# A change to a kernel

A Trainium2 kernel in Tile. Each change is traced through the code before it is run; then its result is given, and at the end why.

## The inputs

From the reference program:

~~~python
D_MODEL = 1024
BATCH = 1
SEQ = 1024
DEPTH = 2
N_MIXERS = 2
N_A_LAYERS = (DEPTH + N_MIXERS - 1) // N_MIXERS
N_B_LAYERS = DEPTH // N_MIXERS
SSM_EXPAND = 2
D_INNER = SSM_EXPAND * D_MODEL
HEAD_DIM = 64
N_HEADS = D_INNER // HEAD_DIM
N_GROUPS = 4
HEADS_PER_GROUP = N_HEADS // N_GROUPS
D_STATE = 128
SSM_CONV = 4
CONV_DIM = D_INNER + 2 * N_GROUPS * D_STATE
D_IN_PROJ = 2 * D_INNER + 2 * N_GROUPS * D_STATE + N_HEADS
CHUNK = 128
DT_MIN = 0.001
DT_MAX = 0.1
CONV_KERNEL = 31
D_FF = -(-8 * D_MODEL // (3 * 256)) * 256
EPS = 1e-5
kernel_name = "hybrid_ssd_conformer_trunk"
_drawn_inputs = setup_inputs
def setup_inputs(seed: int = 0) -> dict:
    key = jax.random.key(seed)
    ks = iter(jax.random.split(key, 40))
    def nrm(shape, scale):
        return jax.random.normal(next(ks), shape, jnp.float32) * scale
    na, nb = N_A_LAYERS, N_B_LAYERS
    x = nrm((BATCH, SEQ, D_MODEL), 1.0)
    u = jax.random.uniform(next(ks), (na, N_HEADS), jnp.float32)
    dt0 = jnp.exp(u * (math.log(DT_MAX) - math.log(DT_MIN)) + math.log(DT_MIN))
    dt0 = jnp.maximum(dt0, 1e-4)
    ssm_dt_bias = dt0 + jnp.log(-jnp.expm1(-dt0))
    ssm_a_log = jnp.log(jax.random.uniform(next(ks), (na, N_HEADS), jnp.float32, 1.0, 16.0))
    return {
        "x": x,
        "ssm_norm": 1.0 + nrm((na, D_MODEL), 0.05),
        "ssm_w_in": nrm((na, D_MODEL, D_IN_PROJ), D_MODEL ** -0.5),
        "ssm_conv_w": nrm((na, SSM_CONV, CONV_DIM), SSM_CONV ** -0.5),
        "ssm_conv_b": nrm((na, CONV_DIM), 0.02),
        "ssm_dt_bias": ssm_dt_bias,
        "ssm_a_log": ssm_a_log,
        "ssm_d": 1.0 + nrm((na, N_HEADS), 0.1),
        "ssm_gate_norm": 1.0 + nrm((na, D_INNER), 0.05),
        "ssm_w_out": nrm((na, D_INNER, D_MODEL), D_INNER ** -0.5),
        "cv_norm": 1.0 + nrm((nb, D_MODEL), 0.05),
        "cv_w_pw1": nrm((nb, D_MODEL, 2 * D_MODEL), D_MODEL ** -0.5),
        "cv_b_pw1": nrm((nb, 2 * D_MODEL), 0.02),
        "cv_dw_w": nrm((nb, CONV_KERNEL, D_MODEL), CONV_KERNEL ** -0.5),
        "cv_dw_b": nrm((nb, D_MODEL), 0.02),
        "cv_ln_g": 1.0 + nrm((nb, D_MODEL), 0.05),
        "cv_ln_b": nrm((nb, D_MODEL), 0.02),
        "cv_w_pw2": nrm((nb, D_MODEL, D_MODEL), D_MODEL ** -0.5),
        "cv_b_pw2": nrm((nb, D_MODEL), 0.02),
        "ffn_norm": 1.0 + nrm((DEPTH, D_MODEL), 0.05),
        "ffn_w_gate": nrm((DEPTH, D_MODEL, D_FF), D_MODEL ** -0.5),
        "ffn_w_up": nrm((DEPTH, D_MODEL, D_FF), D_MODEL ** -0.5),
        "ffn_w_down": nrm((DEPTH, D_FF, D_MODEL), D_FF ** -0.5),
        "final_norm": 1.0 + nrm((D_MODEL,), 0.05),
    }
def setup_inputs(seed=0):
    import zlib
    import numpy as np
    out = dict(_drawn_inputs(seed))
    spreads = {}
    factors = {'cv_norm': 2.73, 'cv_b_pw1': 6.642, 'cv_dw_b': 11.923, 'cv_ln_b': 7.398, 'cv_b_pw2': 4.492}
    for name, (base, spread) in spreads.items():
        noise = np.random.default_rng([zlib.crc32(name.encode()), seed]).standard_normal(out[name].shape)
        drawn = base * np.exp(spread * noise) if base else spread * noise
        out[name] = __import__('jax').numpy.asarray(drawn.astype(out[name].dtype))
    for name, factor in factors.items():
        out[name] = (out[name] * factor).astype(out[name].dtype)
    return out
~~~

## The kernel

This version passes the check below.

~~~python
from collections import deque
from contextlib import ExitStack
import concourse.bass as bass
import concourse.tile as tile
from concourse import mybir
from concourse.masks import make_identity
F32 = mybir.dt.float32
F32R = mybir.dt.float32r
AF = mybir.ActivationFunctionType
ALU = mybir.AluOpType
AX = mybir.AxisListType
PSUM = bass.MemoryType.PSUM
P = 128
L = 1024
D = 1024
T = 512
KD = D // P
NG = 4
NZ = T // P
DFF = 2816
NF = DFF // P
EPS = 1e-5
_PAR = [("ssm_norm", 8), ("conv_w", 96), ("conv_b", 24), ("gate", 16), ("dskip", 16),
        ("cv_norm", 8), ("b_pw1", 16), ("dw_w", 248), ("dw_b", 8), ("ln_g", 8), ("ln_b", 8),
        ("b_pw2", 8), ("ffn_norm", 16), ("final", 8), ("a_log", 32), ("dt_bias", 1)]
PAR_OFF = {}
_o = 0
for _n, _w in _PAR:
    PAR_OFF[_n] = _o
    _o += _w
PAR_N = _o
NBIG = 15
NSMALL = 6
AHEAD = 1
class Slots:
    def __init__(self, pool, prefix, n, shape):
        self.pool, self.prefix, self.shape = pool, prefix, shape
        self.free = deque(range(n))
        self.own = {}
        self.cnt = 0
    def new(self, name, dt=F32):
        i = self.free.popleft()
        self.cnt += 1
        t = self.pool.tile(self.shape, dt, tag=f"{self.prefix}{i}", name=f"{name}_{self.prefix}{self.cnt}")
        self.own[id(t)] = (i, t)
        return t
    def drop(self, *ts):
        for t in ts:
            i, _ = self.own.pop(id(t))
            self.free.append(i)
class Unit:
    def __init__(self, run, load=None):
        self.run, self.load = run, load
def weave(main, fill):
    out, n, m, j = [], len(main), len(fill), 0
    for i, f in enumerate(main):
        out.append(f)
        want = (i + 1) * m // n
        out += fill[j:want]
        j = want
    return out
class Trunk:
    def __init__(self, ctx, tc, io):
        self.tc, self.nc, self.io = tc, tc.nc, io
        self.cp = ctx.enter_context(tc.tile_pool(name="cp", bufs=1))
        self.wp = ctx.enter_context(tc.tile_pool(name="wp", bufs=1))
        self.ps = ctx.enter_context(tc.tile_pool(name="ps", bufs=4, space=PSUM))
        self.big = Slots(self.cp, "b", NBIG, [P, 4, T])
        self.small = Slots(self.cp, "s", NSMALL, [P, T])
        self.n = 0
        self.flip = 0
    def nm(self, s):
        self.n += 1
        return f"{s}_{self.n}"
    def bank(self, tag):
        return self.ps.tile([P, T], F32, tag=tag, name=self.nm(tag))
    def bank2(self):
        self.flip ^= 1
        return self.bank("mm" if self.flip else "ss")
    def consts(self):
        nc, cp = self.nc, self.cp
        self.par = cp.tile([P, PAR_N], F32, name="par")
        nc.sync.dma_start(self.par, self.io["par"])
        self.ident = cp.tile([P, P], F32, name="ident")
        make_identity(nc, self.ident)
        self.ones = cp.tile([P, P], F32, name="ones")
        nc.gpsimd.memset(self.ones, 1.0)
        self.avg = cp.tile([P, P], F32, name="avg")
        nc.gpsimd.memset(self.avg, 1.0 / D)
        self.le = cp.tile([P, P], F32, name="le")
        nc.gpsimd.affine_select(out=self.le, in_=self.ones, pattern=[[1, P]], compare_op=ALU.is_ge,
                                fill=0.0, base=0, channel_multiplier=-1)
        self.gt = cp.tile([P, P], F32, name="gt")
        nc.gpsimd.affine_select(out=self.gt, in_=self.ones, pattern=[[-1, P]], compare_op=ALU.is_gt,
                                fill=0.0, base=0, channel_multiplier=1)
        self.gtr = cp.tile([P, P], F32R, name="gtr")
        nc.vector.tensor_copy(self.gtr, self.gt)
        self.sel = cp.tile([8, 8, 64], F32R, name="sel")
        tmp = self.small.new("selo")
        selo = tmp[:8].rearrange("h (q c) -> h q c", c=64)
        nc.gpsimd.memset(selo, 1.0)
        nc.gpsimd.affine_select(out=selo, in_=selo, pattern=[[1, 8], [0, 64]], compare_op=ALU.is_equal,
                                fill=0.0, base=0, channel_multiplier=-1)
        nc.vector.tensor_copy(self.sel, selo)
        self.small.drop(tmp)
        self.cw = cp.tile([P, 120], F32, name="cw")
        o = PAR_OFF["conv_w"]
        nc.vector.tensor_scalar(self.cw, self.par[:, o:o + 120], 0.5, None, op0=ALU.mult)
        self.spare = cp.tile([P, 1], F32, name="spare")
        nc.gpsimd.memset(self.spare, 1.0)
        self.gh = cp.tile([P, 16], F32, name="gh")
        o = PAR_OFF["gate"]
        nc.vector.tensor_scalar(self.gh, self.par[:, o:o + 16], 0.5, None, op0=ALU.mult)
    def pcol(self, name, i, n=1):
        o = PAR_OFF[name] + i
        return self.par[:, o:o + n]
    def split(self, hi, lo, src):
        self.nc.scalar.activation(hi, src, AF.Copy)
        self.nc.vector.tensor_tensor(lo, src, hi.bitcast(F32), ALU.subtract)
    def weight(self, src, kk, cols=P):
        nc = self.nc
        st = self.wp.tile([P, 8, P], F32, tag="wst", bufs=2, name=self.nm("wst"))
        stv = st.rearrange("p k c -> p (k c)")[:, :kk * cols].rearrange("p (k c) -> p k c", c=cols)
        nc.sync.dma_start(stv, src)
        out = []
        for k0 in range(0, kk, 4):
            n = min(4, kk - k0)
            hi = self.wp.tile([P, 4, P], F32R, tag="whi", bufs=4, name=self.nm("whi"))
            lo = self.wp.tile([P, 4, P], F32R, tag="wlo", bufs=4, name=self.nm("wlo"))
            self.split(hi[:, :n, :cols], lo[:, :n, :cols], stv[:, k0:k0 + n])
            out += [(hi[:, k, :cols], lo[:, k, :cols]) for k in range(n)]
        return out
    def gemm(self, acc, w, rhs):
        n, tot = 0, 3 * len(w)
        for (wh, wl), (xh, xl) in zip(w, rhs):
            for a, b in ((wl, xh), (wh, xl), (wh, xh)):
                self.nc.tensor.matmul(acc, a, b, start=n == 0, stop=n == tot - 1)
                n += 1
    def sq_add(self, key, x):
        nc = self.nc
        if key not in self.sums:
            self.sums[key] = self.small.new("ssum")
            nc.scalar.activation(self.sums[key], x, AF.Square)
            return
        s = self.sums[key]
        q = self.small.new("sq")
        nc.scalar.activation(q, x, AF.Square)
        nc.vector.tensor_tensor(s, s, q, ALU.add)
        self.small.drop(q)
    def sqrt_table(self):
        self.nc.scalar.activation(self.spare, self.spare, AF.Sqrt)
    def rstd_a(self, key, n, tag="ss"):
        nc = self.nc
        s = self.sums.pop(key)
        st = self.bank(tag)
        for z in range(NZ):
            nc.tensor.matmul(st[:, z:z + 1], s[:, z * P:(z + 1) * P], self.ones[:, :1], start=True, stop=True)
        self.small.drop(s)
        w = self.cp.tile([P, 16], F32, tag="stat", bufs=3, name=self.nm("stat"))
        v, r, t = w[:, 0:4], w[:, 4:8], w[:, 8:12]
        nc.vector.tensor_scalar(v, st[:, :4], 1.0 / n, EPS, op0=ALU.mult, op1=ALU.add)
        nc.scalar.activation(r, v, AF.Sqrt)
        nc.vector.reciprocal(r, r)
        nc.vector.tensor_tensor(t, r, r, ALU.mult)
        nc.vector.tensor_tensor(t, t, v, ALU.mult)
        nc.vector.tensor_scalar(t, t, -0.5, 1.5, op0=ALU.mult, op1=ALU.add)
        nc.vector.tensor_tensor(r, r, t, ALU.mult)
        dg = self.small.new("dg")
        d3 = dg.rearrange("p (z l) -> p z l", l=P)
        nc.vector.tensor_tensor(d3, self.ident.unsqueeze(1).to_broadcast([P, NZ, P]),
                                r.unsqueeze(2).to_broadcast([P, NZ, P]), ALU.mult)
        return dg
    def rstd_b(self, dg, tag="ss"):
        bc = self.bank(tag)
        self.nc.tensor.matmul(bc, self.ones, dg, start=True, stop=True)
        self.small.drop(dg)
        return bc
    def hv(self, b):
        return [self.h[b][d // 4][:, d % 4] for d in range(KD)]
    def norm_u(self, b, gname, g0=0, keep=None):
        nc = self.nc
        st = {}
        def first():
            st["dg"] = self.rstd_a(("h", b), D)
        def second():
            bc = self.rstd_b(st["dg"])
            if keep is not None:
                nc.scalar.activation(keep, bc, AF.Copy)
            if b in self.UB:
                self.big.drop(*self.UB.pop(b))
            bigs, u = [], []
            for d in range(KD):
                if d % 4 == 0:
                    bigs += [self.big.new("uhi", F32R), self.big.new("ulo", F32R)]
                hi, lo = bigs[-2][:, d % 4], bigs[-1][:, d % 4]
                t = self.small.new("un")
                nc.vector.scalar_tensor_tensor(t, self.hv(b)[d], self.pcol(gname, g0 + d), bc,
                                               op0=ALU.mult, op1=ALU.mult)
                self.split(hi, lo, t)
                self.small.drop(t)
                u.append((hi, lo))
            self.U[b], self.UB[b] = u, bigs
        return [Unit(first), Unit(second)]
    def raw_u(self, b, gname):
        nc = self.nc
        bigs, u = [], []
        for d in range(KD):
            if d % 4 == 0:
                bigs += [self.big.new("rhi", F32R), self.big.new("rlo", F32R)]
            hi, lo = bigs[-2][:, d % 4], bigs[-1][:, d % 4]
            x, g = self.hv(b)[d], self.pcol(gname, d)
            nc.scalar.activation(hi, x, AF.Copy, scale=g)
            nc.vector.scalar_tensor_tensor(lo, x, g, hi.bitcast(F32), op0=ALU.mult, op1=ALU.subtract)
            self.sq_add(("h", b), x)
            u.append((hi, lo))
        return u, bigs
    def drop_u(self, b):
        return Unit(lambda: self.big.drop(*self.UB.pop(b)))
    def load_x(self, b):
        for q in range(2):
            t = self.cp.tile([P, 4, T], F32, name=f"h{b}{q}")
            self.h[b].append(t)
            for j in range(4):
                self.nc.sync.dma_start(t[:, j], self.io["xT"][4 * q + j, :, b * T:(b + 1) * T])
    def x_sums(self, b):
        for x in self.hv(b):
            self.sq_add(("h", b), x)
    def mixer_setup(self):
        nc = self.nc
        b = self.big
        self.c_am = b.new("am", F32R)
        self.c_em = b.new("em")
        self.c_xd = b.new("xd")
        self.c_H = b.new("H")
        self.c_bc = b.new("bct")
        self.c_ms = b.new("ms")
        self.mix_bigs = [self.c_am, self.c_em, self.c_xd, self.c_H, self.c_bc, self.c_ms]
        self.EM = [self.c_em[:, i] for i in range(3)]
        self.EB = [self.c_em[:, 3], self.c_ms[:, 3]]
        self.XDT = [self.c_xd[:, 0], self.c_xd[:, 1]]
        self.XDD = [self.c_xd[:, 2], self.c_xd[:, 3]]
        self.CBM, self.BTOK, self.HT = (self.c_ms[:, i] for i in range(3))
        self.nE = self.nA = 0
        self.carry = self.cp.tile([P, 24, 3], F32, name="carry")
        self.XS, self.SZ, self.YN = {}, {}, {}
    def dt_path(self, b, u=None, fac=None):
        st = {}
        def load():
            st["w"] = self.weight(self.io["w_dt"], 8, 32)
        def gemm():
            st["acc"] = self.bank("mm")
            self.gemm(st["acc"][:32], st["w"], u or self.U[b])
        return [Unit(gemm, load), Unit(lambda: self.dt_post(b, st["acc"], fac))]
    def dt_post(self, b, acc, fac):
        nc, cp = self.nc, self.cp
        raw = self.small.new("dtraw")
        o = PAR_OFF["dt_bias"]
        if fac is not None:
            nc.vector.tensor_tensor(raw[:32], acc[:32], fac[:32], ALU.mult)
            acc = raw
        nc.vector.tensor_scalar(raw[:32], acc[:32], self.par[:32, o:o + 1], None, op0=ALU.add)
        tp = self.bank("ss")
        for z in range(NZ):
            nc.tensor.transpose(tp[:, z * 32:(z + 1) * 32], raw[:32, z * P:(z + 1) * P], self.ident[:32, :32])
        self.small.drop(raw)
        k = cp.tile([P, 4, 128], F32, tag="dtk", name=self.nm("dtk"))
        sa, sb = self.small.new("dta"), self.small.new("dtb")
        ar = cp.tile([P, 2, 128], F32R, tag="dtr", name=self.nm("dtr"))
        dt, a, dd, et = (k[:, i] for i in range(4))
        v, m, e, t = (sa[:, 128 * i:128 * i + 128] for i in range(4))
        t2, p = (sb[:, 128 * i:128 * i + 128] for i in range(2))
        ts, tt, stt = nc.vector.tensor_scalar, nc.vector.tensor_tensor, nc.vector.scalar_tensor_tensor
        nc.vector.tensor_copy(v, tp[:, :128])
        ts(m, v, 0.0, None, op0=ALU.max)
        stt(e, m, -2.0, v, op0=ALU.mult, op1=ALU.add)
        nc.scalar.activation(e, e, AF.Exp)
        ts(t, e, 2.0, None, op0=ALU.add)
        nc.vector.reciprocal(t, t)
        tt(t, t, e, ALU.mult)
        tt(t2, t, t, ALU.mult)
        ts(p, t2, 1.0 / 15, None, op0=ALU.mult)
        for c in (13, 11, 9, 7, 5, 3):
            stt(p, p, 1.0 / c, t2, op0=ALU.add, op1=ALU.mult)
        stt(p, p, 1.0, t, op0=ALU.add, op1=ALU.mult)
        stt(dt, p, 2.0, m, op0=ALU.mult, op1=ALU.add)
        self.small.drop(sa, sb)
        ea = cp.tile([P, 32], F32, tag="ea", name=self.nm("ea"))
        nc.scalar.activation(ea, self.pcol("a_log", 0, 32), AF.Exp)
        stt(a.rearrange("p (z h) -> p z h", h=32), dt.rearrange("p (z h) -> p z h", h=32), -1.0,
            ea.unsqueeze(1).to_broadcast([P, NZ, 32]), op0=ALU.mult, op1=ALU.mult)
        nc.scalar.activation(ar[:, 0], a, AF.Copy)
        tt(ar[:, 1], a, ar[:, 0].bitcast(F32), ALU.subtract)
        q = self.bank("ss")
        nc.tensor.matmul(q[:, :128], self.gt, a, start=True, stop=True)
        nc.tensor.matmul(q[:, 128:256], self.ones, a, start=True, stop=True)
        nc.scalar.activation(dd, q[:, :128], AF.Exp)
        tt(dd, dd, dt, ALU.mult)
        nc.scalar.activation(et, q[:, 128:256], AF.Exp)
        z3 = lambda x: x.rearrange("p (z h) -> p z h", h=32)
        self.dt, self.a, self.dd, self.et = z3(dt), z3(a), z3(dd), z3(et)
        self.ah, self.al = z3(ar[:, 0].bitcast(F32)), z3(ar[:, 1].bitcast(F32))
    def conv4(self, b, c, acc, dst, fac=None):
        nc = self.nc
        raw = self.cp.tile([P, T + 3], F32, tag="raw", bufs=2, name=self.nm("raw"))
        if b == 0:
            nc.gpsimd.memset(raw[:, :3], 0.0)
        else:
            nc.gpsimd.tensor_copy(raw[:, :3], self.carry[:, c])
        if fac is None:
            nc.scalar.activation(raw[:, 3:], acc, AF.Copy)
        else:
            nc.vector.tensor_tensor(raw[:, 3:], acc, fac, ALU.mult)
        if b == 0:
            nc.gpsimd.tensor_copy(self.carry[:, c], raw[:, T:])
        v = self.small.new("v")
        w = lambda k: self.cw[:, 4 * c + k:4 * c + k + 1]
        nc.scalar.activation(v, raw[:, 3:], AF.Identity, scale=w(3), bias=self.cw[:, 96 + c:97 + c])
        for k in (2, 1, 0):
            nc.vector.scalar_tensor_tensor(v, raw[:, k:k + T], w(k), v, op0=ALU.mult, op1=ALU.add)
        nc.scalar.activation(dst, v, AF.Tanh)
        nc.vector.scalar_tensor_tensor(dst, dst, 1.0, v, op0=ALU.add, op1=ALU.mult)
        self.small.drop(v)
    def in_proj(self, i, u=None, fac=None):
        b, g = divmod(i, NG)
        par = i % 2
        W = {}
        def load(n):
            W[n] = self.weight(self.io["w_in"][10 * g + n], 8)
        def gemm(n):
            W["acc", n] = self.bank("mm")
            self.gemm(W["acc", n], W.pop(n), u if u and n < 2 else self.U[b])
        def run(n):
            if ("acc", n) not in W:
                gemm(n)
            acc = W.pop(("acc", n))
            if n < 2:
                self.conv4(b, 16 + 4 * n + g, acc, self.c_bc[:, 2 * n + par], fac)
            elif n < 6:
                if n == 2:
                    self.XS[i] = self.big.new("xs")
                self.conv4(b, 4 * g + n - 2, acc, self.XS[i][:, n - 2])
            else:
                if n == 6:
                    self.SZ[i] = self.big.new("sz")
                s = self.SZ[i][:, n - 6]
                self.nc.scalar.activation(s, acc, AF.Tanh, scale=0.5)
                self.nc.vector.scalar_tensor_tensor(s, s, 1.0, acc, op0=ALU.add, op1=ALU.mult)
        units = [Unit(lambda n=n: run(n), lambda n=n: load(n)) for n in range(10)]
        if u:
            return [Unit(lambda n=n: gemm(n), lambda n=n: load(n)) for n in range(2)], [
                Unit(lambda n=n: run(n)) for n in range(2)] + units[2:]
        return units
    def ssd(self, i):
        nc = self.nc
        b, g = divmod(i, NG)
        par = i % 2
        BT, CT = self.c_bc[:, par], self.c_bc[:, 2 + par]
        H = self.c_H[:, g]
        zs = lambda z: slice(z * P, (z + 1) * P)
        hs = slice(8 * g, 8 * g + 8)
        st = {}
        tt = nc.vector.tensor_tensor
        r4 = lambda x: x.rearrange("p (j l) -> p j l", l=P)
        r8 = lambda x: x.rearrange("p (h q) -> p h q", q=64)
        head = lambda x, z: x[:, z, hs].unsqueeze(2).to_broadcast([P, 8, 64])
        first = lambda z: b == 0 and z == 0
        last = lambda z: b == 1 and z == NZ - 1
        def prep():
            ac = self.bank("ss")
            for z in range(NZ):
                nc.tensor.matmul(ac[:8, zs(z)], self.a[:, z, hs], self.le, start=True, stop=True)
            ea = self.small.new("eacs")
            nc.scalar.activation(ea[:8], ac[:8], AF.Exp)
            er = self.cp.tile([8, 2, T], F32R, tag="er", name=self.nm("er"))
            self.split(er[:, 0], er[:, 1], ea[:8])
            self.small.drop(ea)
            st["er"] = er
            cb = self.bank("ss")
            for z in range(NZ):
                nc.tensor.matmul(cb[:, zs(z)], BT[:, zs(z)], CT[:, zs(z)], start=True, stop=True)
            tt(r4(self.CBM), r4(cb), self.le.unsqueeze(1).to_broadcast([P, NZ, P]), ALU.mult)
            bt = self.bank("ss")
            for z in range(NZ):
                nc.tensor.transpose(bt[:, zs(z)], BT[:, zs(z)], self.ident)
            nc.scalar.activation(self.BTOK, bt, AF.Copy)
        def A(z):
            for q in range(2):
                amh, aml = self.c_am[:, self.nA % 2], self.c_am[:, 2 + self.nA % 2]
                self.nA += 1
                h4 = slice(8 * g + 4 * q, 8 * g + 4 * q + 4)
                lb = self.le.unsqueeze(1).to_broadcast([P, 4, P])
                nc.gpsimd.tensor_tensor(r4(amh), lb, self.ah[:, z, h4].unsqueeze(2).to_broadcast([P, 4, P]), ALU.mult)
                tt(r4(aml), lb, self.al[:, z, h4].unsqueeze(2).to_broadcast([P, 4, P]), ALU.mult)
                st["am", z, q] = (amh, aml)
            xt = self.bank("ss")
            for j in range(4):
                nc.tensor.transpose(xt[:, zs(j)], self.XS[i][:, j, zs(z)], self.ident)
            tt(r8(self.XDT[z % 2]), r8(xt), head(self.dt, z), ALU.mult)
            if not last(z):
                tt(r8(self.XDD[z % 2]), r8(xt), head(self.dd, z), ALU.mult)
        def B(z):
            for q in range(2):
                amh, aml = st.pop(("am", z, q))
                sg = self.bank("ss")
                nc.tensor.matmul(sg, self.gtr, aml, start=True, stop=False)
                nc.tensor.matmul(sg, self.gtr, amh, start=False, stop=True)
                E = self.EM[self.nE % 3]
                self.nE += 1
                nc.scalar.activation(E, sg, AF.Exp)
                tt(r4(E), r4(E), self.CBM[:, zs(z)].unsqueeze(1).to_broadcast([P, 4, P]), ALU.mult)
                st["m", z, q] = E
            if not first(z):
                eb = self.bank("ss")
                for j in range(4):
                    lt = self.sel.rearrange("p q c -> p (q c)")[:, zs(j)]
                    nc.tensor.matmul(eb[:, zs(j)], lt, st["er"][:, 1, zs(z)], start=True, stop=False)
                    nc.tensor.matmul(eb[:, zs(j)], lt, st["er"][:, 0, zs(z)], start=False, stop=True)
                nc.scalar.activation(self.EB[z % 2], eb, AF.Copy)
        def C(z):
            XS, SZ = self.XS[i], self.SZ[i]
            EB = self.EB[z % 2]
            if not first(z):
                O = self.bank("ss")
                for j in range(4):
                    nc.tensor.matmul(O[:, zs(j)], H[:, zs(j)], CT[:, zs(z)], start=True, stop=True)
                tt(EB, EB, O, ALU.mult)
            Y = self.bank("ss")
            for q in range(2):
                E = st.pop(("m", z, q))
                for r in range(4):
                    hh = 4 * q + r
                    po = 64 * (hh % 2)
                    nc.tensor.matmul(Y[po:po + 64, zs(hh // 2)], self.XDT[z % 2][:, hh * 64:(hh + 1) * 64],
                                     E[:, zs(r)], start=True, stop=True)
            if not last(z):
                S = self.bank("ss")
                nc.tensor.matmul(S, self.BTOK[:, zs(z)], self.XDD[z % 2], start=True, stop=True)
                if first(z):
                    nc.scalar.activation(H, S, AF.Copy)
                else:
                    nc.gpsimd.tensor_tensor(r8(self.HT), r8(H), head(self.et, z), ALU.mult)
                    tt(H, self.HT, S, ALU.add)
            if not first(z):
                tt(EB, EB, Y, ALU.add)
            for j in range(4):
                src = Y[:, zs(j)] if first(z) else EB[:, zs(j)]
                nc.vector.scalar_tensor_tensor(EB[:, zs(j)], XS[:, j, zs(z)], self.pcol("dskip", 4 * g + j), src,
                                               op0=ALU.mult, op1=ALU.add)
            tt(SZ[:, :, zs(z)], SZ[:, :, zs(z)], r4(EB), ALU.mult)
            if z == 0:
                self.sums["g", i] = self.small.new("gsum")
            sq = self.small.new("gsq")
            nc.scalar.activation(r4(sq), SZ[:, :, zs(z)], AF.Square, scale=0.5)
            nc.vector.tensor_reduce(self.sums["g", i][:, zs(z)], sq.rearrange("p (j l) -> p l j", l=P),
                                    axis=AX.X, op=ALU.add)
            self.small.drop(sq)
        def t1():
            self.big.drop(self.XS.pop(i))
            st["dg"] = self.rstd_a(("g", i), 512)
        def t2():
            SZ = self.SZ.pop(i)
            bc = self.rstd_b(st["dg"])
            yh, yl = self.big.new("yh", F32R), self.big.new("yl", F32R)
            for j in range(4):
                nc.vector.scalar_tensor_tensor(SZ[:, j], SZ[:, j], self.gh[:, 4 * g + j:4 * g + j + 1], bc,
                                               op0=ALU.mult, op1=ALU.mult)
                self.split(yh[:, j], yl[:, j], SZ[:, j])
            self.big.drop(SZ)
            self.YN[i] = (yh, yl)
        steps = [prep, lambda: A(0), lambda: B(0), lambda: A(1)]
        for z in range(NZ):
            steps.append(lambda z=z: C(z))
            if z + 1 < NZ:
                steps.append(lambda z=z: B(z + 1))
            if z + 2 < NZ:
                steps.append(lambda z=z: A(z + 2))
        return [Unit(f) for f in steps + [t1, t2]]
    def add_h(self, b, d, acc, done=False):
        h = self.hv(b)[d]
        self.nc.vector.tensor_tensor(h, h, acc, ALU.add)
        if done:
            self.sq_add(("h", b), h)
    def w_out(self, i):
        b, g = divmod(i, NG)
        W = {}
        def load(d):
            W[d] = self.weight(self.io["w_out"][8 * g + d], 4)
        def run(d):
            yh, yl = self.YN[i]
            acc = self.bank("mm")
            self.gemm(acc, W.pop(d), [(yh[:, j], yl[:, j]) for j in range(4)])
            self.add_h(b, d, acc, g == NG - 1)
            if d == KD - 1:
                self.big.drop(yh, yl)
        return [Unit(lambda d=d: run(d), lambda d=d: load(d)) for d in range(KD)]
    def ffn(self, l, f0, nf, blocks, done=()):
        nc = self.nc
        hid, W = {b: [] for b in blocks}, {}
        def hl(b, f):
            t = hid[b][f // 2]
            return t[:, f % 2], t[:, 2 + f % 2]
        def load_gu(f, s):
            W[f, s] = self.weight(self.io["w_gu"][l, f0 + f, :, s], 8)
        def gu(f, s):
            w = W.pop((f, s))
            for b in blocks:
                W["acc", b, s] = self.bank2()
                self.gemm(W["acc", b, s], w, self.U[b])
            if s == 0:
                return
            for b in blocks:
                if f % 2 == 0:
                    hid[b].append(self.big.new("hid", F32R))
                t = self.small.new("sg")
                nc.scalar.activation(t, W.pop(("acc", b, 0)), AF.Silu)
                nc.vector.tensor_tensor(t, t, W.pop(("acc", b, 1)), ALU.mult)
                self.split(*hl(b, f), t)
                self.small.drop(t)
        def load_dn(d):
            W["d", d] = self.weight(self.io["w_dn"][l, d, :, f0:f0 + nf], nf)
        def dn(d):
            w = W.pop(("d", d))
            if d == 0 and done:
                self.sqrt_table()
            for b in blocks:
                acc = self.bank2()
                self.gemm(acc, w, [hl(b, f) for f in range(nf)])
                self.add_h(b, d, acc, b in done)
                if d == KD - 1:
                    self.big.drop(*hid[b])
        return ([Unit(lambda f=f, s=s: gu(f, s), lambda f=f, s=s: load_gu(f, s)) for f in range(nf) for s in range(2)],
                [Unit(lambda d=d: dn(d), lambda d=d: load_dn(d)) for d in range(KD)])
    def chain(self, *specs):
        parts = [self.ffn(*s) for s in specs]
        out = list(parts[0][0])
        for (_, dn), nxt in zip(parts, parts[1:] + [None]):
            if nxt:
                out += nxt[0][:1] + dn + nxt[0][1:]
            else:
                out += dn
        return out
    def pw1(self, b):
        nc = self.nc
        W = {}
        def load(j, s):
            W[j, s] = self.weight(self.io["w_pw1"][j, :, s], 8)
        def run(j, s):
            W["acc", s] = self.bank2()
            self.gemm(W["acc", s], W.pop((j, s)), self.U[b])
            if s == 0:
                return
            if b == 0 and j % 2 == 0:
                self.ci.append(self.big.new("ci"))
            dst = self.ci[j // 2].rearrange("p (a q) t -> p a (q t)", a=2)[:, j % 2, b * T:(b + 1) * T]
            t = self.small.new("sig")
            nc.scalar.activation(t, W.pop(("acc", 1)), AF.Sigmoid, bias=self.pcol("b_pw1", 8 + j))
            nc.vector.scalar_tensor_tensor(dst, W.pop(("acc", 0)), self.pcol("b_pw1", j), t, op0=ALU.add, op1=ALU.mult)
            self.small.drop(t)
            if j == 7:
                self.big.drop(*self.UB.pop(b))
        return [Unit(lambda j=j, s=s: run(j, s), lambda j=j, s=s: load(j, s)) for j in range(8) for s in range(2)]
    def conv31(self, b, delay):
        nc, tc = self.nc, self.tc
        def tile_(j):
            keep = tc.cur_priority
            tc.cur_priority = keep + delay
            if j % 4 == 0:
                self.co[b].append(self.big.new("co"))
            c = self.co[b][j // 4][:, j % 4]
            x = self.ci[j // 2].rearrange("p (a q) t -> p a (q t)", a=2)[:, j % 2]
            w = lambda s: self.pcol("dw_w", 31 * j + 30 - s)
            nc.vector.tensor_scalar(c, x[:, b * T:(b + 1) * T], w(0), self.pcol("dw_b", j), op0=ALU.mult, op1=ALU.add)
            for s in range(1, 31):
                if b == 0:
                    nc.vector.scalar_tensor_tensor(c[:, s:], x[:, :T - s], w(s), c[:, s:], op0=ALU.mult, op1=ALU.add)
                else:
                    nc.vector.scalar_tensor_tensor(c, x[:, T - s:2 * T - s], w(s), c, op0=ALU.mult, op1=ALU.add)
            if b == 1 and j % 2 == 1:
                self.big.drop(self.ci[j // 2])
            tc.cur_priority = keep
        return [Unit(lambda j=j: tile_(j)) for j in range(8)]
    def cnorm(self, b):
        nc = self.nc
        st = {}
        cs = lambda: [self.co[b][j // 4][:, j % 4] for j in range(8)]
        def total():
            s = st["s"] = self.small.new("msum")
            c = cs()
            nc.vector.tensor_tensor(s, c[0], c[1], ALU.add)
            for x in c[2:]:
                nc.vector.tensor_tensor(s, s, x, ALU.add)
        def center():
            mu = self.bank2()
            nc.tensor.matmul(mu, self.avg, st["s"], start=True, stop=True)
            self.small.drop(st["s"])
            for c in cs():
                nc.vector.tensor_tensor(c, c, mu, ALU.subtract)
                self.sq_add(("c", b), c)
        def first():
            st["dg"] = self.rstd_a(("c", b), D)
        def second():
            bc = self.rstd_b(st["dg"])
            bigs, u = [], []
            for j, c in enumerate(cs()):
                if j % 4 == 0:
                    bigs += [self.big.new("lh", F32R), self.big.new("ll", F32R)]
                nc.vector.tensor_tensor(c, c, bc, ALU.mult)
                nc.scalar.activation(c, c, AF.Silu, scale=self.pcol("ln_g", j), bias=self.pcol("ln_b", j))
                hi, lo = bigs[-2][:, j % 4], bigs[-1][:, j % 4]
                self.split(hi, lo, c)
                u.append((hi, lo))
            self.big.drop(*self.co[b])
            self.LU[b], self.LB[b] = u, bigs
        return [Unit(f) for f in (total, center, first, second)]
    def pw2(self, b):
        nc = self.nc
        W = {}
        def load(d):
            W[d] = self.weight(self.io["w_pw2"][d], 8)
        def run(d):
            acc = self.bank2()
            self.gemm(acc, W.pop(d), self.LU[b])
            h = self.hv(b)[d]
            nc.vector.scalar_tensor_tensor(h, acc, self.pcol("b_pw2", d), h, op0=ALU.add, op1=ALU.add)
            self.sq_add(("h", b), h)
            if d == KD - 1:
                self.big.drop(*self.LB[b])
        return [Unit(lambda d=d: run(d), lambda d=d: load(d)) for d in range(KD)]
    def final(self, b):
        nc = self.nc
        st = {}
        def first():
            st["dg"] = self.rstd_a(("h", b), D)
        def second():
            bc = self.rstd_b(st["dg"])
            for d in range(KD):
                h = self.hv(b)[d]
                nc.vector.scalar_tensor_tensor(h, h, self.pcol("final", d), bc, op0=ALU.mult, op1=ALU.mult)
                nc.sync.dma_start(self.io["yT"][d, :, b * T:(b + 1) * T], h)
        return [Unit(first), Unit(second)]
    def run(self):
        self.h = {0: [], 1: []}
        self.U, self.UB, self.sums, self.LU, self.LB = {}, {}, {}, {}, {}
        self.ci, self.co = [], {0: [], 1: []}
        call = lambda f, *a: Unit(lambda: f(*a))
        self.consts()
        self.load_x(0)
        self.mixer_setup()
        fac = self.small.new("fac")
        raw, rb = self.raw_u(0, "ssm_norm")
        dt = self.dt_path(0, raw, fac)
        early, ip = self.in_proj(0, raw, fac)
        nu = self.norm_u(0, "ssm_norm", 0, fac)
        q = dt[:1] + early[:1] + nu[:1] + early[1:] + nu[1:] + dt[1:] + ip[:2]
        q += [call(lambda: self.big.drop(*rb)), call(lambda: self.small.drop(fac))] + ip[2:]
        q += [call(self.load_x, 1)]
        for i in range(8):
            wo = self.w_out(i - 1) if i else []
            post = []
            if i == 3:
                dtp = self.dt_path(1)
                ip = self.in_proj(4)
                fill = [self.drop_u(0), call(self.x_sums, 1)] + wo[:2] + self.norm_u(1, "ssm_norm") + wo[2:]
                fill += ip[:1] + dtp[:1] + ip[1:]
                post = dtp[1:]
            elif i < 7:
                ip = self.in_proj(i + 1)
                fill = ip[:3] + wo + ip[3:]
            else:
                ag, ad = self.ffn(0, 18, 4, [0])
                fill = [self.drop_u(1)] + wo[:2] + self.norm_u(0, "ffn_norm") + wo[2:] + ag[:6]
            q += weave(self.ssd(i), fill) + post
        q += [Unit(lambda: self.big.drop(*self.mix_bigs))]
        q += ag[6:] + weave(self.w_out(7), ad)
        n1 = self.norm_u(1, "ffn_norm")
        c = self.chain((0, 8, 5, [0]), (0, 13, 5, [0]), (0, 0, 4, [0, 1]), (0, 4, 4, [0, 1], [0]))
        q += c[:1] + n1[:1] + c[1:3] + n1[1:] + c[3:]
        n0 = self.norm_u(0, "cv_norm")
        p1, cv = self.pw1(0), self.conv31(0, 4000)
        c = self.chain((0, 8, 7, [1]), (0, 15, 5, [1]), (0, 20, 2, [1], [1]))
        q += n0[:1] + c[:1] + n0[1:] + c[1:2]
        for j in range(8):
            q += p1[2 * j:2 * j + 2] + (cv[j:j + 1] if j < 4 else [])
        ln, p2 = self.cnorm(0), self.pw2(0)
        n = len(c) - 12
        q += cv[4:] + c[2:n - 4] + ln[:1] + c[n - 4:n - 2] + ln[1:2] + c[n - 2:n] + ln[2:3] + c[n:n + 2] + ln[3:] + c[n + 2:]
        n1 = self.norm_u(1, "cv_norm")
        q += n1[:1] + p2[:4] + n1[1:] + p2[4:]
        p1, cv = self.pw1(1), self.conv31(1, 4000)
        n0 = self.norm_u(0, "ffn_norm", 8)
        q += n0[:1]
        for j in range(8):
            q += p1[2 * j:2 * j + 2] + cv[j:j + 1]
            if j == 0:
                q += n0[1:]
        c = self.chain((1, 0, 7, [0]), (1, 7, 7, [0]), (1, 14, 2, [0]))
        ln, p2 = self.cnorm(1), self.pw2(1)
        n1 = self.norm_u(1, "ffn_norm", 8)
        n = len(c) - 12
        q += c[:n - 4] + ln[:1] + c[n - 4:n - 2] + ln[1:2] + c[n - 2:n] + ln[2:3] + c[n:n + 2] + ln[3:] + c[n + 2:-6]
        q += p2 + n1[:1] + c[-6:-3] + n1[1:] + c[-3:]
        f0, f1 = self.final(0), self.final(1)
        c = self.chain((1, 16, 3, [0, 1]), (1, 19, 3, [0, 1], [0]), (1, 0, 7, [1]), (1, 7, 7, [1]), (1, 14, 2, [1], [1]))
        n = 2 * (6 + 8)
        q += c[:n + 2] + f0[:1] + c[n + 2:n + 4] + f0[1:] + c[n + 4:] + f1
        self.emit(q)
    def emit(self, q):
        loads = [k for k, u in enumerate(q) if u.load]
        done = 0
        for k, u in enumerate(q):
            while done < len(loads) and (loads[done] <= k or sum(1 for x in loads[:done] if x >= k) < 1 + AHEAD):
                q[loads[done]].load()
                done += 1
            u.run()
def build(nc, tc, io):
    with ExitStack() as ctx:
        Trunk(ctx, tc, io).run()
def layout(inputs):
    import numpy as np
    f = {k: np.asarray(v) for k, v in inputs.items()}
    cols = lambda v: v.reshape(-1, P).T
    def tiles(w, k):
        return w.reshape(k, P, -1, P).transpose(2, 1, 0, 3)
    pieces = {
        "ssm_norm": cols(f["ssm_norm"][0]),
        "conv_w": f["ssm_conv_w"][0].reshape(4, 24, P).transpose(2, 1, 0).reshape(P, 96),
        "conv_b": cols(f["ssm_conv_b"][0]),
        "gate": cols(f["ssm_gate_norm"][0]),
        "dskip": cols(np.repeat(f["ssm_d"][0], 64)),
        "cv_norm": cols(f["cv_norm"][0]),
        "b_pw1": cols(f["cv_b_pw1"][0]),
        "dw_w": f["cv_dw_w"][0].reshape(31, 8, P).transpose(2, 1, 0).reshape(P, 248),
        "dw_b": cols(f["cv_dw_b"][0]),
        "ln_g": cols(f["cv_ln_g"][0]),
        "ln_b": cols(f["cv_ln_b"][0]),
        "b_pw2": cols(f["cv_b_pw2"][0]),
        "ffn_norm": f["ffn_norm"].reshape(16, P).T,
        "final": cols(f["final_norm"]),
        "a_log": np.broadcast_to(f["ssm_a_log"][0], (P, 32)),
        "dt_bias": np.tile(f["ssm_dt_bias"][0], 4).reshape(P, 1),
    }
    a = {"par": np.concatenate([pieces[n] for n, _ in _PAR], axis=1)}
    a["xT"] = f["x"][0].T.reshape(KD, P, L)
    w = f["ssm_w_in"][0]
    t = tiles(w[:, :5120], 8)
    order = []
    for g in range(NG):
        order += [32 + g, 36 + g] + [16 + 4 * g + j for j in range(4)] + [4 * g + j for j in range(4)]
    a["w_in"] = t[order]
    a["w_dt"] = w[:, 5120:].reshape(8, P, 32).transpose(1, 0, 2)
    wo = f["ssm_w_out"][0].reshape(4, 4, P, 8, P).transpose(0, 3, 2, 1, 4)
    a["w_out"] = wo.reshape(32, P, 4, P)
    gu = np.stack([f["ffn_w_gate"].reshape(2, 8, P, NF, P), f["ffn_w_up"].reshape(2, 8, P, NF, P)], axis=0)
    a["w_gu"] = gu.transpose(1, 4, 3, 0, 2, 5)
    a["w_dn"] = f["ffn_w_down"].reshape(2, NF, P, 8, P).transpose(0, 3, 2, 1, 4)
    a["w_pw1"] = f["cv_w_pw1"][0].reshape(8, P, 2, 8, P).transpose(3, 1, 2, 0, 4)
    a["w_pw2"] = tiles(f["cv_w_pw2"][0], 8)
    return {k: np.ascontiguousarray(v) for k, v in a.items()}
def kernel(**inputs):
    import concourse.bacc as _bacc
    from concourse.bass_utils import run_bass_kernel_spmd as _run
    arrays = layout(inputs)
    nc = _bacc.Bacc("TRN2", target_bir_lowering=False, num_devices=1)
    io = {}
    for name, a in arrays.items():
        io[name] = nc.dram_tensor(name, a.shape, mybir.dt.from_np(a.dtype), kind="ExternalInput").ap()
    io["yT"] = nc.dram_tensor("yT", (KD, P, L), F32, kind="ExternalOutput").ap()
    with tile.TileContext(nc) as tc:
        build(nc, tc, io)
    r = _run(nc, [arrays], core_ids=[0])
    return r.results[0]["yT"].reshape(D, L).T.reshape(1, L, D)
~~~

## The check

Each version is built for the chip and then run in the instruction-level simulator with its race detector on. The run must end, and the outputs must be finite and agree with the reference within bounds. A version can fail by a data race, a semaphore race, a deadlock, NaN or inf, wrong values, a read of memory that it has not written, or a refusal by the build. The simulator fills memory that was never written with NaN and refuses most reads of bytes that still belong to an earlier tile. Tile gives a tile its slot at its first write; tiles of one tag take their slots in the order in which the code first writes them, while other ready work may be reordered; a deadlock over slots is found when the kernel is built. The race detector takes semaphore waits and drains, with what follows from them, as order. Queue order serves between TensorE's matmuls and transposes, except in the row-tile case below; on another engine it does not order a compute instruction's write after an earlier compute instruction's read, whatever the distance. It also counts as data races, when nothing orders them, two engines on one PSUM bank and 32-partition quadrant, reads included; two matmuls from different row tiles of one tiling mode into one bank and quadrant; and two Pool instructions in which different Q7 cores both read or both write the same 16 partitions, the cores being counted from each operand's start partition. A wait on an engine's compute instruction covers its earlier compute instructions. Most reads of SBUF or PSUM bytes last written under another tensor's name are refused, padding included.

## Change 1, to the kernel above

~~~diff
--- before.py
+++ after.py
@@ -64,19 +64,25 @@
         self.tc, self.nc, self.io = tc, tc.nc, io
         self.cp = ctx.enter_context(tc.tile_pool(name="cp", bufs=1))
         self.wp = ctx.enter_context(tc.tile_pool(name="wp", bufs=1))
-        self.ps = ctx.enter_context(tc.tile_pool(name="ps", bufs=4, space=PSUM))
+        self.ps = ctx.enter_context(tc.tile_pool(name="ps", bufs=1, space=PSUM))
+        self.banks(mm=(0, 1, 2, 3), ss=(4, 5, 6, 7))
         self.big = Slots(self.cp, "b", NBIG, [P, 4, T])
         self.small = Slots(self.cp, "s", NSMALL, [P, T])
         self.n = 0
-        self.flip = 0
+        self.weng = None
     def nm(self, s):
         self.n += 1
         return f"{s}_{self.n}"
+    def banks(self, **use):
+        self.use, self.turn = use, dict.fromkeys(use, 0)
     def bank(self, tag):
-        return self.ps.tile([P, T], F32, tag=tag, name=self.nm(tag))
+        if tag not in self.use:
+            tag = "all" if "all" in self.use else "mm"
+        i = self.use[tag][self.turn[tag] % len(self.use[tag])]
+        self.turn[tag] += 1
+        return self.ps.tile([P, T], F32, tag=f"p{i}", name=self.nm(f"p{i}"))
     def bank2(self):
-        self.flip ^= 1
-        return self.bank("mm" if self.flip else "ss")
+        return self.bank("all")
     def consts(self):
         nc, cp = self.nc, self.cp
         self.par = cp.tile([P, PAR_N], F32, name="par")
@@ -107,16 +113,15 @@
         o = PAR_OFF["conv_w"]
         nc.vector.tensor_scalar(self.cw, self.par[:, o:o + 120], 0.5, None, op0=ALU.mult)
         self.spare = cp.tile([P, 1], F32, name="spare")
-        nc.gpsimd.memset(self.spare, 1.0)
         self.gh = cp.tile([P, 16], F32, name="gh")
         o = PAR_OFF["gate"]
         nc.vector.tensor_scalar(self.gh, self.par[:, o:o + 16], 0.5, None, op0=ALU.mult)
     def pcol(self, name, i, n=1):
         o = PAR_OFF[name] + i
         return self.par[:, o:o + n]
-    def split(self, hi, lo, src):
+    def split(self, hi, lo, src, eng=None):
         self.nc.scalar.activation(hi, src, AF.Copy)
-        self.nc.vector.tensor_tensor(lo, src, hi.bitcast(F32), ALU.subtract)
+        (eng or self.nc.vector).tensor_tensor(lo, src, hi.bitcast(F32), ALU.subtract)
     def weight(self, src, kk, cols=P):
         nc = self.nc
         st = self.wp.tile([P, 8, P], F32, tag="wst", bufs=2, name=self.nm("wst"))
@@ -127,7 +132,7 @@
             n = min(4, kk - k0)
             hi = self.wp.tile([P, 4, P], F32R, tag="whi", bufs=4, name=self.nm("whi"))
             lo = self.wp.tile([P, 4, P], F32R, tag="wlo", bufs=4, name=self.nm("wlo"))
-            self.split(hi[:, :n, :cols], lo[:, :n, :cols], stv[:, k0:k0 + n])
+            self.split(hi[:, :n, :cols], lo[:, :n, :cols], stv[:, k0:k0 + n], self.weng)
             out += [(hi[:, k, :cols], lo[:, k, :cols]) for k in range(n)]
         return out
     def gemm(self, acc, w, rhs):
@@ -136,19 +141,24 @@
             for a, b in ((wl, xh), (wh, xl), (wh, xh)):
                 self.nc.tensor.matmul(acc, a, b, start=n == 0, stop=n == tot - 1)
                 n += 1
-    def sq_add(self, key, x):
-        nc = self.nc
+    def sq_add(self, key, x, pool=False):
+        nc = self.nc
+        def square(to):
+            if pool:
+                nc.gpsimd.tensor_tensor(to, x, x, ALU.mult)
+            else:
+                nc.scalar.activation(to, x, AF.Square)
         if key not in self.sums:
             self.sums[key] = self.small.new("ssum")
-            nc.scalar.activation(self.sums[key], x, AF.Square)
+            square(self.sums[key])
             return
         s = self.sums[key]
         q = self.small.new("sq")
-        nc.scalar.activation(q, x, AF.Square)
+        square(q)
         nc.vector.tensor_tensor(s, s, q, ALU.add)
         self.small.drop(q)
-    def sqrt_table(self):
-        self.nc.scalar.activation(self.spare, self.spare, AF.Sqrt)
+    def sqrt_table(self, s):
+        self.nc.scalar.activation(self.spare, s[:, :1], AF.Sqrt)
     def rstd_a(self, key, n, tag="ss"):
         nc = self.nc
         s = self.sums.pop(key)
@@ -211,7 +221,7 @@
             x, g = self.hv(b)[d], self.pcol(gname, d)
             nc.scalar.activation(hi, x, AF.Copy, scale=g)
             nc.vector.scalar_tensor_tensor(lo, x, g, hi.bitcast(F32), op0=ALU.mult, op1=ALU.subtract)
-            self.sq_add(("h", b), x)
+            self.sq_add(("h", b), x, d % 2 == 0)
             u.append((hi, lo))
         return u, bigs
     def drop_u(self, b):
@@ -249,7 +259,7 @@
             st["w"] = self.weight(self.io["w_dt"], 8, 32)
         def gemm():
             st["acc"] = self.bank("mm")
-            self.gemm(st["acc"][:32], st["w"], u or self.U[b])
+            self.gemm(st["acc"][:32], st["w"], self.U[b] if u is None else u)
         return [Unit(gemm, load), Unit(lambda: self.dt_post(b, st["acc"], fac))]
     def dt_post(self, b, acc, fac):
         nc, cp = self.nc, self.cp
@@ -328,7 +338,7 @@
             W[n] = self.weight(self.io["w_in"][10 * g + n], 8)
         def gemm(n):
             W["acc", n] = self.bank("mm")
-            self.gemm(W["acc", n], W.pop(n), u if u and n < 2 else self.U[b])
+            self.gemm(W["acc", n], W.pop(n), self.U[b] if u is None or n > 1 else u)
         def run(n):
             if ("acc", n) not in W:
                 gemm(n)
@@ -346,7 +356,7 @@
                 self.nc.scalar.activation(s, acc, AF.Tanh, scale=0.5)
                 self.nc.vector.scalar_tensor_tensor(s, s, 1.0, acc, op0=ALU.add, op1=ALU.mult)
         units = [Unit(lambda n=n: run(n), lambda n=n: load(n)) for n in range(10)]
-        if u:
+        if u is not None:
             return [Unit(lambda n=n: gemm(n), lambda n=n: load(n)) for n in range(2)], [
                 Unit(lambda n=n: run(n)) for n in range(2)] + units[2:]
         return units
@@ -520,8 +530,8 @@
             W["d", d] = self.weight(self.io["w_dn"][l, d, :, f0:f0 + nf], nf)
         def dn(d):
             w = W.pop(("d", d))
-            if d == 0 and done:
-                self.sqrt_table()
+            if d == 1 and done:
+                self.sqrt_table(self.sums["h", done[0]])
             for b in blocks:
                 acc = self.bank2()
                 self.gemm(acc, w, [hl(b, f) for f in range(nf)])
@@ -535,7 +545,7 @@
         out = list(parts[0][0])
         for (_, dn), nxt in zip(parts, parts[1:] + [None]):
             if nxt:
-                out += nxt[0][:1] + dn + nxt[0][1:]
+                out += nxt[0][:2] + dn + nxt[0][2:]
             else:
                 out += dn
         return out
@@ -569,12 +579,16 @@
             c = self.co[b][j // 4][:, j % 4]
             x = self.ci[j // 2].rearrange("p (a q) t -> p a (q t)", a=2)[:, j % 2]
             w = lambda s: self.pcol("dw_w", 31 * j + 30 - s)
-            nc.vector.tensor_scalar(c, x[:, b * T:(b + 1) * T], w(0), self.pcol("dw_b", j), op0=ALU.mult, op1=ALU.add)
+            acc = self.bank("cv")
+            nc.vector.tensor_scalar(acc, x[:, b * T:(b + 1) * T], w(0), self.pcol("dw_b", j), op0=ALU.mult, op1=ALU.add)
             for s in range(1, 31):
                 if b == 0:
-                    nc.vector.scalar_tensor_tensor(c[:, s:], x[:, :T - s], w(s), c[:, s:], op0=ALU.mult, op1=ALU.add)
+                    nc.vector.scalar_tensor_tensor(acc[:, s:], x[:, :T - s], w(s), acc[:, s:], op0=ALU.mult, op1=ALU.add)
                 else:
-                    nc.vector.scalar_tensor_tensor(c, x[:, T - s:2 * T - s], w(s), c, op0=ALU.mult, op1=ALU.add)
+                    nc.vector.scalar_tensor_tensor(acc if s < 30 else c, x[:, T - s:2 * T - s], w(s), acc,
+                                                   op0=ALU.mult, op1=ALU.add)
+            if b == 0:
+                nc.scalar.activation(c, acc, AF.Copy)
             if b == 1 and j % 2 == 1:
                 self.big.drop(self.ci[j // 2])
             tc.cur_priority = keep
@@ -639,6 +653,7 @@
                 nc.sync.dma_start(self.io["yT"][d, :, b * T:(b + 1) * T], h)
         return [Unit(first), Unit(second)]
     def run(self):
+        nc = self.nc
         self.h = {0: [], 1: []}
         self.U, self.UB, self.sums, self.LU, self.LB = {}, {}, {}, {}, {}
         self.ci, self.co = [], {0: [], 1: []}
@@ -647,11 +662,16 @@
         self.load_x(0)
         self.mixer_setup()
         fac = self.small.new("fac")
-        raw, rb = self.raw_u(0, "ssm_norm")
+        raw = []
         dt = self.dt_path(0, raw, fac)
         early, ip = self.in_proj(0, raw, fac)
+        dt[0].load()
+        early[0].load()
+        u, rb = self.raw_u(0, "ssm_norm")
+        raw += u
         nu = self.norm_u(0, "ssm_norm", 0, fac)
-        q = dt[:1] + early[:1] + nu[:1] + early[1:] + nu[1:] + dt[1:] + ip[:2]
+        dt[0].load = early[0].load = None
+        q = dt[:1] + nu + early + dt[1:] + ip[:2]
         q += [call(lambda: self.big.drop(*rb)), call(lambda: self.small.drop(fac))] + ip[2:]
         q += [call(self.load_x, 1)]
         for i in range(8):
@@ -670,15 +690,15 @@
                 ag, ad = self.ffn(0, 18, 4, [0])
                 fill = [self.drop_u(1)] + wo[:2] + self.norm_u(0, "ffn_norm") + wo[2:] + ag[:6]
             q += weave(self.ssd(i), fill) + post
-        q += [Unit(lambda: self.big.drop(*self.mix_bigs))]
+        q += [Unit(lambda: self.big.drop(*self.mix_bigs)), call(self.phase, 8)]
         q += ag[6:] + weave(self.w_out(7), ad)
         n1 = self.norm_u(1, "ffn_norm")
         c = self.chain((0, 8, 5, [0]), (0, 13, 5, [0]), (0, 0, 4, [0, 1]), (0, 4, 4, [0, 1], [0]))
         q += c[:1] + n1[:1] + c[1:3] + n1[1:] + c[3:]
         n0 = self.norm_u(0, "cv_norm")
-        p1, cv = self.pw1(0), self.conv31(0, 4000)
+        p1, cv = self.pw1(0), self.conv31(0, 1000)
         c = self.chain((0, 8, 7, [1]), (0, 15, 5, [1]), (0, 20, 2, [1], [1]))
-        q += n0[:1] + c[:1] + n0[1:] + c[1:2]
+        q += n0[:1] + c[:1] + n0[1:] + c[1:2] + [call(self.phase, 6, nc.gpsimd)]
         for j in range(8):
             q += p1[2 * j:2 * j + 2] + (cv[j:j + 1] if j < 4 else [])
         ln, p2 = self.cnorm(0), self.pw2(0)
@@ -686,7 +706,7 @@
         q += cv[4:] + c[2:n - 4] + ln[:1] + c[n - 4:n - 2] + ln[1:2] + c[n - 2:n] + ln[2:3] + c[n:n + 2] + ln[3:] + c[n + 2:]
         n1 = self.norm_u(1, "cv_norm")
         q += n1[:1] + p2[:4] + n1[1:] + p2[4:]
-        p1, cv = self.pw1(1), self.conv31(1, 4000)
+        p1, cv = self.pw1(1), self.conv31(1, 1200)
         n0 = self.norm_u(0, "ffn_norm", 8)
         q += n0[:1]
         for j in range(8):
@@ -698,12 +718,16 @@
         n1 = self.norm_u(1, "ffn_norm", 8)
         n = len(c) - 12
         q += c[:n - 4] + ln[:1] + c[n - 4:n - 2] + ln[1:2] + c[n - 2:n] + ln[2:3] + c[n:n + 2] + ln[3:] + c[n + 2:-6]
+        q += [call(self.phase, 8)]
         q += p2 + n1[:1] + c[-6:-3] + n1[1:] + c[-3:]
         f0, f1 = self.final(0), self.final(1)
         c = self.chain((1, 16, 3, [0, 1]), (1, 19, 3, [0, 1], [0]), (1, 0, 7, [1]), (1, 7, 7, [1]), (1, 14, 2, [1], [1]))
         n = 2 * (6 + 8)
         q += c[:n + 2] + f0[:1] + c[n + 2:n + 4] + f0[1:] + c[n + 4:] + f1
         self.emit(q)
+    def phase(self, n, weng=None):
+        self.banks(all=tuple(range(n)), cv=tuple(range(n, 8)))
+        self.weng = weng
     def emit(self, q):
         loads = [k for k, u in enumerate(q) if u.load]
         done = 0
~~~

### Trace

1. Hunks in order.
- `__init__`: PSUM pool becomes `bufs=1`, tags `p0`..`p7`; `banks(mm=(0,1,2,3), ss=(4,5,6,7))`; `weng`.
- `bank`/`bank2`: fixed round robin inside a group, falling back to "all" or "mm".
- `consts`: the memset of `spare` is removed.
- `split`/`weight`: `lo` may be written by another engine.
- `sq_add`: the square may run on Pool. `sqrt_table(s)`: Sqrt of `s[:, :1]` into `spare`.
- `raw_u`: even d squares on Pool.
- `dt_path`/`in_proj`: tests become `u is None`.
- `dn`: table load at d == 1. `chain`: two units of the next part come before `dn`.
- `conv31`: accumulates in a "cv" bank; delays 1000 and 1200.
- `run`: `raw` filled late, two loads called by hand, new unit order, `phase` calls.

2. PSUM space. Each tile is [128, 512] fp32, 2 KiB, one bank. Eight tags times one slot is eight banks, exactly PSUM.

3. Names and empty groups. `phase(8)` sets `cv=()`, and `% len(self.use[tag])` would divide by zero if "cv" were asked for. `conv31(0)` units are all queued after `call(self.phase, 6, nc.gpsimd)`, and those of `conv31(1)` come before the next `call(self.phase, 8)`. "cv" is therefore only asked for with banks 6 and 7. "mm" and "ss" fall to "all" in a phase; "all" falls to "mm" before one. `nc` is bound at the top of `run`.

4. `spare`. Its only reader was the old `sqrt_table`; now it is only written. The input is `self.sums["h", done[0]]` at d == 1. At d == 0 `add_h(..., b in done)` ran `sq_add`, which creates the key after the earlier norm popped it. Every done list has the single block 0 or 1. The sum is positive and finite.

5. Pool operands. `nc.gpsimd.tensor_tensor(to, x, x, ALU.mult)` reads h and writes a small tile; the weight split reads `wst` and `hi` and writes `lo`. All are SBUF at partition 0, so each Q7 core keeps its own 16 partitions. An F32R output from Pool also occurs with `amh`. Cross-engine order comes from Tile's tracking.

6. conv31 arithmetic. The first instruction writes all 512 columns of `acc`. For b = 0, s = 1, 15, 30 update `acc[:, s:]` from `x[:, :T - s]`; then `nc.scalar.activation(c, acc, AF.Copy)`. For b = 1, s = 1..29 write `acc`, and s = 30 writes `c` from `acc`. Each Vector instruction has at most one PSUM tensor input and a 4-byte output, legal by the Trainium skill's PSUM page. Later matmuls in banks 6 and 7 use `start=True`, which overwrites whatever the bits held.

7. Big slots, since `nxt[0][:2]` now includes `gu(0,1)`, which takes a `hid` before the old `hid` is dropped. Is 15 enough?
- First chain: U0 and U1 are 8. Hid 3, +1 makes 12; third part at its overlap 8+3+2 = 13; fourth 8+4+2 = 14.
- Second chain: pw1(0) peaks at U0 4, U1 4, hid 1, ci 4, co 1 = 14, then U0 drops. With U1 4, ci 4, co 2 = 10, seven columns give hid 4 = 14, and the overlap unit gives 15. No allocation follows before `dn(7)` drops 4. The next overlap is 10+3+1 = 14.
- The length is 14+2+8+8+2+8+2+8 = 52, n = 40. The second part's dn occupies 34..41, so `ln[3:]` after `c[40:42]` sees 10+1 = 11, takes 4 for 15, then drops co. It fits exactly.
- Third chain: 4+2+4+1 = 11, and `ln[3:]` likewise reaches 11. Last chain: 8+4+2 = 14.
`popleft` never meets an empty deque.

8. Slice alignment in the last chain: 6+2+8+4+2+8 = 30 = n+2, so `f0[:1]` comes after all eight adds to h0, and the pair `c[n+2:n+4]` is gu(1,0), gu(1,1).

9. Startup loads. `raw` is the same list object in both closures, filled by `raw += u` before any gemm runs. Queue: dt0, nu, nu, early0, early1 (index 4), dt_post, ip0, ip1, two drops, ip2 (10). At k = 0 `emit` loads early1 and ip2, so four weights are outstanding before the dt gemm is written: eight `whi` tiles over `bufs=4`. Does this lock? whi 5 and 6 need the dt gemm, which needs only raw u, whi and wlo 1 and 2 and p0. whi 7 and 8 need early0's gemm, which needs raw u, whi and wlo 3 and 4 and p1. Neither waits for a later weight, and other ready work may be reordered, nu's Sqrt included. There is no cycle.

10. Startup banks: dt p0, early0 p1, early1 p2, ip2 p3, ip3 p0, the last after `dt_post` in the code. `fac` is written in nu's second unit, before `dt_post` and `conv4` read it.

11. Banks held across units at i = 3, the sharpest place. fill has 23 units against 15 steps. dt gemm is fill 13, ip1..ip4 are 14..17, and `dt_post` is in `post`, after everything. Round robin over four banks: dt gets x, ip1..ip3 the others, ip4 again x. Formerly any free slot served. Now ip4's gemm waits for the only reader of the dt accumulator, `tensor_scalar(raw[:32], acc[:32], ...)`, written later. Does that reader depend on ip4?

12. It needs the small tile `dtraw`, whose tag orders it behind earlier owners. The weave gives after B(3): ip3, ip4; then C(3); ip5; t1; ip6, ip7; t2; ip8, ip9. With gsum in g and free [a,b,c,d,e]: v of ip3 takes a, v of ip4 b, gsq c, v of ip5 d. t1 drops g, and dg takes e. t2 drops e, leaving [a,b,c,d,g,e]. `dtraw` takes a, whose last owner is ip3's v, released without ip4. The reader can therefore go early, x is freed and ip4 proceeds. The `dtk` tile is a later write that does not hold the accumulator. No cycle closes, though by a single tag.

13. Other held banks. gu with two blocks holds four of eight, with at most one or two norm banks between. In phase 6 gu or pw1 holds one between neighbouring units. C(z) holds O, Y, S, three of four ss banks. ag pairs in mm are adjacent, with only ss work between. At each `phase` call no accumulator awaits a later unit.

14. Delayed convolutions use banks 6 and 7, which no phase-6 matmul tile takes. Phase 8 tiles on p6 and p7 wait for their release, and the convolutions need only ci, `par` and co slots freed earlier. No bank is shared by two live tiles.

15. Weighing. No wrong index, unwritten read or illegal operand was found. The riskiest new access is ip4's gemm on the bank of the i = 3 dt accumulator, closed by `raw = self.small.new("dtraw")` landing on ip3's tag. The startup over-prefetch is second. Both rest on ready work passing a blocked first write. The forecast is a pass, with deadlock as the main remaining risk.

Verdict before the run: it passes the check (chance of passing: 80 in 100).

### Result

The version passed the check.

## Why change 1 passed

A near version deadlocked:

~~~text
DeadlockException: Deadlock detected!
Tile p4_1920_13027 (needed by I-13028, InstMatmult from kernel.py::610) is waiting for a slot of tag 'p4' of pool 'ps' (bufs=1); all of that tag's slots are held by p4_1884_12849.
Tile whi_1966_13349 (needed by I-13351, InstActivation from kernel.py::125) is waiting for a slot of tag 'whi' of pool 'wp' (bufs=4); all of that tag's slots are held by whi_1950_13262, whi_1954_13298, whi_1958_13314, whi_1962_13332.
Tile wst_1973_13381 (needed by I-13382, InstDMACopy from kernel.py::131) is waiting for a slot of tag 'wst' of pool 'wp' (bufs=2); all of that tag's slots are held by wst_1965_13347, wst_1969_13364.
[cut]
~~~

From that version to this one:

~~~diff
--- before.py
+++ after.py
@@ -81,7 +81,5 @@
         i = self.use[tag][self.turn[tag] % len(self.use[tag])]
         self.turn[tag] += 1
-        r = self.ps.tile([P, T], F32, tag=f"p{i}", name=self.nm(f"p{i}"))
-        print("BANK", i, tag, self.n, getattr(self,"kk",None), self.tc.cur_priority)
-        return r
+        return self.ps.tile([P, T], F32, tag=f"p{i}", name=self.nm(f"p{i}"))
     def bank2(self):
         return self.bank("all")
@@ -548,5 +546,5 @@
         for (_, dn), nxt in zip(parts, parts[1:] + [None]):
             if nxt:
-                out += nxt[0][:1] + dn + nxt[0][1:]
+                out += nxt[0][:2] + dn + nxt[0][2:]
             else:
                 out += dn
@@ -738,5 +736,4 @@
                 q[loads[done]].load()
                 done += 1
-            self.kk=k
             u.run()
 def build(nc, tc, io):
~~~

The easiest place to break is a gate accumulator carried over a part's down projection while banks rotate by number. `gu(f, 0)` fills a bank that only the Silu of `gu(f, 1)` reads. The line that keeps it right is `out += nxt[0][:2] + dn + nxt[0][2:]`: that Silu, and its small tile, are written before `dn`.

With `[:1]`, the second overlap in phase 6 runs gate, five `dn` units, then `center`. That makes `mu` the sixth bank request after the gate, so it wraps onto the gate's bank. Silu's tile `t` comes later in a small tag that a `center` square tile `q` used, and `q` needs `c` minus `mu`. So `mu` waits for the gate's bank, the gate for Silu, Silu for `q`, and `q` for `mu`.

The message fits. `kernel.py::610`, counted with the near version's two extra lines, is `nc.tensor.matmul(mu, self.avg, ...)`. The names differ by 1920 - 1884 = 36: six weight loads of five names, five `dn` banks, and `mu` itself. The `whi` and `wst` waits are likely the backlog. Which convolution norm stopped is not pinned.

The deciding rule, first writes of one tag in code order with `bufs=1`, comes from the stated check and the message. The prints and `self.kk` are inert.

On a chip. No chip run of this version is shown, and a pass in the simulator leaves that open.

The trace in hindsight. The forecast was right. 

Step 13 comes nearest, with "In phase 6 gu or pw1 holds one between neighbouring units", but it does not follow the `[:2]` hunk to its purpose. Step 7 uses that hunk only to count big slots. The cycle through `mu` and `center`'s small tiles was never tested.

Step 12's rotation recounts correctly: `dtraw` lands on the tag of ip3's `v`. Together with step 9's startup prefetch, it leaned on blocked first writes being passed by ready work; the build passing settles both doubts. The slot totals of step 7 (15, 14, 11, 14) and the chain length 52 hold.

To carry over. When PSUM tiles move from a shared pool of free slots to fixed banks taken in rotation, list each accumulator whose reader is written some units later. Count bank requests up to the wrap, and check that its reader's output tile does not queue behind work needing the wrapped bank.
